# A change to a kernel

A Trainium2 kernel in raw Bass. Each change is traced through the code before it is run; then its result is given, and at the end why.

## The inputs

From the reference program:

~~~python
D_MODEL = 1024
BATCH = 1
SEQ = 1024
DEPTH = 2
DEC_BATCH = 8
DEC_SEQ = 16
PAST_LEN = 512
CHUNK = 64
N_MIXERS = 2
N_A = (DEPTH + 1) // 2
N_B = DEPTH // 2
A_HEADS = 16
A_KV_HEADS = 4
A_HEAD_DIM = D_MODEL // A_HEADS
A_GROUP = A_HEADS // A_KV_HEADS
IDX_HEADS = 8
IDX_DIM = 64
TOPK_MAX = 256
Q_BLOCK = 128
A_SPLITS = [A_HEADS * A_HEAD_DIM, A_KV_HEADS * A_HEAD_DIM, A_KV_HEADS * A_HEAD_DIM,
            IDX_HEADS * IDX_DIM, IDX_DIM, IDX_HEADS]
A_IN = sum(A_SPLITS)
GLA_HEADS = 4
GLA_DK = D_MODEL // 2 // GLA_HEADS
GLA_DV = D_MODEL // GLA_HEADS
GLA_RANK = 16
GLA_TAU = 16.0
GLA_CHUNK = 64
B_SPLITS = [GLA_HEADS * GLA_DK, GLA_HEADS * GLA_DK, GLA_HEADS * GLA_DV, D_MODEL, GLA_RANK]
B_IN = sum(B_SPLITS)
D_FF = 4 * D_MODEL
EPS = 1e-6
kernel_name = 'dsa_gla_streaming_encoder_step'
_drawn_inputs = setup_inputs
def setup_inputs(seed: int = 0) -> dict:
    key = jax.random.key(seed)
    ks = jax.random.split(key, 20)
    f32 = jnp.float32
    nrm = lambda k, shp, s: jax.random.normal(k, shp, f32) * s
    return {
        'x_prompt': nrm(ks[0], (BATCH, SEQ, D_MODEL), 1.0),
        'x_sample': nrm(ks[1], (DEC_BATCH, DEC_SEQ, D_MODEL), 1.0),
        'cache_k': nrm(ks[2], (N_A, DEC_BATCH, PAST_LEN, A_KV_HEADS, A_HEAD_DIM), 1.0),
        'cache_v': nrm(ks[3], (N_A, DEC_BATCH, PAST_LEN, A_KV_HEADS, A_HEAD_DIM), 1.0),
        'cache_kidx': nrm(ks[4], (N_A, DEC_BATCH, PAST_LEN, IDX_DIM), 1.0),
        'state_gla': nrm(ks[5], (N_B, DEC_BATCH, GLA_HEADS, GLA_DK, GLA_DV), 1.0),
        'norm_mix': 1.0 + nrm(ks[6], (DEPTH, D_MODEL), 0.01),
        'norm_ffn': 1.0 + nrm(ks[7], (DEPTH, D_MODEL), 0.01),
        'norm_final': 1.0 + nrm(ks[8], (D_MODEL,), 0.01),
        'a_w_in': nrm(ks[9], (N_A, D_MODEL, A_IN), D_MODEL ** -0.5),
        'a_w_o': nrm(ks[10], (N_A, A_HEADS * A_HEAD_DIM, D_MODEL), (A_HEADS * A_HEAD_DIM) ** -0.5),
        'b_w_in': nrm(ks[11], (N_B, D_MODEL, B_IN), D_MODEL ** -0.5),
        'b_w_a2': nrm(ks[12], (N_B, GLA_RANK, GLA_HEADS * GLA_DK), GLA_RANK ** -0.5),
        'b_b_a': nrm(ks[13], (N_B, GLA_HEADS * GLA_DK), 0.1),
        'b_norm': 1.0 + nrm(ks[14], (N_B, GLA_DV), 0.01),
        'b_w_o': nrm(ks[15], (N_B, GLA_HEADS * GLA_DV, D_MODEL), (GLA_HEADS * GLA_DV) ** -0.5),
        'ffn_w_up': nrm(ks[16], (DEPTH, D_MODEL, D_FF), D_MODEL ** -0.5),
        'ffn_w_down': nrm(ks[17], (DEPTH, D_FF, D_MODEL), D_FF ** -0.5),
    }
def setup_inputs(seed=0):
    import zlib
    import numpy as np
    out = dict(_drawn_inputs(seed))
    spreads = {}
    factors = {}
    for name, (base, spread) in spreads.items():
        noise = np.random.default_rng([zlib.crc32(name.encode()), seed]).standard_normal(out[name].shape)
        drawn = base * np.exp(spread * noise) if base else spread * noise
        out[name] = __import__('jax').numpy.asarray(drawn.astype(out[name].dtype))
    for name, factor in factors.items():
        out[name] = (out[name] * factor).astype(out[name].dtype)
    return out
~~~

## The kernel

This version passes the check below. Parts that the changes do not touch are left out, as marked.

~~~python
from contextlib import ExitStack
import numpy as np
import concourse.bass as bass
from concourse import mybir
F32 = mybir.dt.float32
F32R = mybir.dt.float32r
U32 = mybir.dt.uint32
BF16 = mybir.dt.bfloat16
F16 = mybir.dt.float16
ACT = mybir.ActivationFunctionType
ALU = mybir.AluOpType
AX = mybir.AxisListType
P = 128
D = 1024
KB = D // P
# ... lines 16 to 18 left out
TOK = NT * P
GRP = 3
NG = NT // GRP
GW = GRP * P
# ... lines 23 to 27 left out
GH, DK, DV, RANK = 4, 128, 256, 16
# ... lines 29 to 31 left out
CW = 256
# ... lines 33 to 40 left out
class Block:
    ended = []
    def __init__(self, nc, name):
        self.nc, self.name, self.ctx, self.sems = nc, name, ExitStack(), []
# ... lines 45 to 54 left out
    def sb(self, name, shape, dt=F32):
        return self.ctx.enter_context(self.nc.sbuf_tensor(f"{self.name}_{name}", shape, dt))
    def ps(self, name, shape, dt=F32):
        return self.ctx.enter_context(self.nc.psum_tensor(f"{self.name}_{name}", shape, dt))
    def sem(self, name):
        self.sems.append(self.nc.alloc_semaphore(f"{self.name}_{name}"))
        return self.sems[-1]
class TwoSlots:
    def __init__(self, *slots):
        self.slots = slots
    def __getitem__(self, at):
        return self.slots[at[1]][(at[0],) + tuple(at[2:])]
class Shared:
    def __init__(self, nc, ctx, name, ident, weights=True, raw0=None):
        def sb(what, shape, dt=F32):
            return ctx.enter_context(nc.sbuf_tensor(f"{name}_{what}", shape, dt))
        self.ident, self.sb = ident, sb
        self.xhi, self.xlo = sb("xT_hi", [P, KB, TOK], F32R), sb("xT_lo", [P, KB, TOK], F32R)
        if raw0 is not None:
            self.raw0 = raw0
        if weights:
            self.add_weights(first_raw=raw0 is not None)
# ... lines 77 to 80 left out
        sb = self.sb
# ... lines 82 to 86 left out
            self.whi, self.wlo = (TwoSlots(z, sb(f"w_{what}1", [P, KB, CW], F32R)) for z, what in ((self.hi0, "hi"), (self.lo0, "lo")))
        else:
            self.whi, self.wlo = sb("w_hi", [P, 2, KB, CW], F32R), sb("w_lo", [P, 2, KB, CW], F32R)
class TokenStage:
    XS = 4
    def __init__(self, b, sh, tag="", src_dram=None, src_sb=None, ready=None, gamma=None, y=None, order=None, banks=None, there=(), last_stored=None, u=None, junk=None, g=None):
        self.b, self.sh, self.src_dram, self.src_sb, self.gamma, self.y = b, sh, src_dram, src_sb, gamma, y
        self.ready = ready
        self.normed = gamma is not None
        self.order = order if order is not None else range(NT)
        self.tile_in = [b.sem(f"{tag}tile_in{i}") for i in range(self.XS)]
        if src_dram is not None:
            self.x = TwoSlots(*there, *(b.sb(f"{tag}x_in{i}", [P, D]) for i in range(len(there), self.XS)))
        self.there, self.last_stored = len(there), last_stored
        if y is None:
            self.psT = banks if banks is not None else b.ps(tag + "psT", [P, 2, 512])
            self.ring = self.psT.shape[1]
        else:
            self.stored = [b.sem(tag + "y_stored0"), b.sem(tag + "y_stored1")]
        if self.normed:
            self.junk = junk if junk is not None else b.sb(tag + "sq_junk", [P, D])
            self.g = g if g is not None else b.sb(tag + "gamma", [P, D])
            self.ss, self.ms, self.rstd = b.sb(tag + "sumsq", [P, NT]), b.sb(tag + "meansq", [P, NT]), b.sb(tag + "rstd", [P, NT])
            self.mhalf = b.sb(tag + "mhalf", [P, 1])
            self.u = u if u is not None else b.sb(tag + "u", [P, 2, D])
            self.gamma_in, self.sumsq_ready = b.sem(tag + "gamma_in"), b.sem(tag + "sumsq_ready")
            self.mhalf_ready, self.ms_ready, self.rstd_ready = b.sem(tag + "mhalf_ready"), b.sem(tag + "ms_ready"), b.sem(tag + "rstd_ready")
            self.u_ready = b.sem(tag + "u_ready")
        self.t_done, self.hi_done, self.lo_done = b.sem(tag + "t_done"), b.sem(tag + "thi_done"), b.sem(tag + "tlo_done")
# ... lines 116 to 185 left out
    def pe_transpose(self, e, t):
# ... lines 187 to 190 left out
        src = self.u[:, t % 2, :] if self.normed else self.tile(t)
# ... lines 192 to 199 left out
    def sp_store(self, e, t):
        e.wait_ge(self.u_ready, t + 1)
        e.dma_start(self.y(t), self.u[:, t % 2, :]).then_inc(self.stored[t % 2], 16)
# ... lines 203 to 207 left out
TERMS = ((0, 0), (0, 1), (1, 0))
def low_half(e, lo, raw, hi, parts=4):
    n = lo.shape[1] // parts
    for i in range(parts):
        part = slice(n * i, n * (i + 1))
        last = e.tensor_tensor(lo[:, part], raw[:, part], hi[:, part], ALU.subtract)
    return last
def wide_of(z):
# ... lines 216 to 223 stand in the diff
        self.pre = pre
        if banks is None:
            self.acc = b.ps("acc", [P, self.NA, 512])
# ... lines 227 to 230 left out
            own = b.sb("stage", [P, NB - (last_slot is not None), width])
# ... lines 232 to 236 left out
        self.whi_done, self.wlo_done = b.sem("whi_done"), b.sem("wlo_done")
        self.first, self.loaded = not preset, loaded
# ... lines 239 to 241 left out
        self.unit_done, self.unit_out, self.next_done = b.sem("unit_done"), b.sem("unit_out"), b.sem("next_done")
# ... lines 243 to 245 left out
        self.stored = [last_slot[1] if i == self.late else b.sem(f"stored{i}") for i in range(NB)]
# ... lines 247 to 249 left out
            self.res = b.sb("residual", [P, NB, self.cw])
        self.units = units = []
        orders = orders or {}
        for ci, c in enumerate(chunks):
            M = c["w"].shape[1]
            if c["form"] == "T":
                us = [dict(c=ci, g=g, j=j, m=min(P, M - j), n=GW) for g in orders.get(ci, range(NG)) for j in range(0, M, P)]
            else:
# ... lines 258 to 265 stand in the diff
            u["sig_before"] = x
        self.of = [[u for u in units if u["c"] == ci] for ci in range(len(chunks))]
# ... lines 268 to 273 left out
            self.n_stores.append(n)
# ... lines 275 to 281 stand in the diff
        return ci
    def first_part(self, r):
        return (slice(None), self.slot(0), slice(KB // 2 * r, KB // 2 * (r + 1)), slice(0, self.width(0)))
# ... lines 285 to 290 left out
    def act_first_hi(self, act, parts=(0, 1)):
        for r in parts:
            if not self.loaded:
                act.wait_ge(self.w0_in[r], 16)
            act.activation(self.sh.whi[self.first_part(r)], self.sh.raw[self.first_part(r)], ACT.Copy).then_inc(self.w0hi_done, 1)
    def dve_first_lo(self, dve, parts=(0, 1)):
        for r in parts:
            dve.wait_ge(self.w0hi_done, r + 1)
# ... lines 299 to 317 stand in the diff
        if ci >= 2:
# ... lines 319 to 325 stand in the diff
        low_half(e, self.sh.wlo[:, self.slot(ci), :, 0:M], self.sh.raw[:, self.slot(ci), :, 0:M],
                 self.sh.whi[:, self.slot(ci), :, 0:M].bitcast(F32), parts).then_inc(self.wlo_done, 1)
    def sp_load_res(self, sp, u):
        if self.residual is not None:
            if u["i"] >= self.NB:
                sp.wait_ge(self.unit_out, u["i"] - self.NB + 1)
# ... lines 332 to 334 left out
    def sp_store(self, sp, u):
        if u["stores"]:
            sp.wait_ge(self.unit_out, u["i"] + 1)
        for dst, view in u["stores"]:
            sp.dma_start(dst, view(self.stage[:, u["i"] % self.NB, :])).then_inc(self.stored[u["i"] % self.NB], 16)
# ... lines 340 to 352 stand in the diff
                sp.wait_ge(self.stored[s], self.n_stores[s])
    def pe_unit(self, pe, u):
        i, NA = u["i"], self.NA
        if u is self.of[u["c"]][0] and u["c"] > 0:
            pe.wait_ge(self.wlo_done, self.splits(u["c"]))
        if i >= NA:
            pe.wait_ge(self.unit_out, i - NA + 1)
        s, last, n = self.slot(u["c"]), KB * len(TERMS) - 1, 0
        w, x = (self.sh.whi, self.sh.wlo), (self.sh.xhi, self.sh.xlo)
        for k in range(KB):
            if i == 0 and self.first and k % (KB // 2) == 0:
                pe.wait_ge(self.w0lo_done, k // (KB // 2) + 1)
            for a, c in TERMS:
                if u["form"] == "T":
                    mm = pe.matmul(self.acc[0:u["m"], i % NA, 0:GW], w[a][:, s, k, u["j"]:u["j"] + u["m"]],
                                   x[c][:, k, u["g"] * GW:(u["g"] + 1) * GW], start=(n == 0), stop=(n == last))
                else:
                    mm = pe.matmul(self.acc[:, i % NA, 0:u["n"]], x[c][:, k, u["t"] * P:(u["t"] + 1) * P],
# ... lines 371 to 391 stand in the diff
            pe.wait_ge(self.wlo_done, self.splits(len(self.chunks)))
        pe.wait_ge(self.unit_out, i - self.NA + 1)
        s, last, n = self.slot(len(self.chunks)), KB * len(TERMS) - 1, 0
        w, xT = (self.sh.whi, self.sh.wlo), (self.sh.xhi, self.sh.xlo)
# ... lines 396 to 417 left out
    def act_sigmoid(self, act, u):
        i, s = u["i"], u["i"] % self.NB
        act.wait_ge(self.unit_done, i + 1 - self.pre)
        if i >= self.NB:
            act.wait_ge(self.unit_out, i - self.NB + 1)
        act.activation(self.sig[:, s, 0:u["n"]], self.acc[:, i % self.NA, 0:u["n"]], ACT.Sigmoid).then_inc(self.sig_done, 1)
# ... lines 424 to 430 stand in the diff
            if self.residual is not None:
                dve.wait_ge(self.res_in[s], 16 * (i // self.NB + 1))
                dve.tensor_tensor(cols, src, self.res[:, s, 0:n], ALU.add).then_inc(self.unit_out, 1)
            else:
                dve.tensor_tensor(cols, src, cols, ALU.add).then_inc(self.unit_out, 1)
        elif u["op"] == "silu":
            dve.wait_ge(self.sig_done, u["sig_before"] + 1)
            dve.tensor_tensor(self.stage[rows, s, 0:n], src, self.sig[rows, s, 0:n], ALU.mult).then_inc(self.unit_out, 1)
        elif u["op"] == "copy":
            dve.tensor_copy(self.stage[rows, s, 0:n], src).then_inc(self.unit_out, 1)
        else:
            dve.tensor_scalar(self.stage[rows, s, 0:n], src, u["op"], None, ALU.mult).then_inc(self.unit_out, 1)
# ... lines 443 to 451 stand in the diff
        for n in runs:
            now, us = us[:n], us[n:]
            out += [(0, u) for u in now] + [(1, u) for u in now]
        assert not us
        return out
# ... lines 457 to 462 left out
    def missing(self, hi):
        return hi > self.halves or (hi == self.halves and self.next_w is None)
    def whole(self, z, hi):
        return z[:, self.slot(hi), :, :]
    def sp_load_w(self, sp, hi):
        if self.missing(hi):
# ... lines 469 to 476 stand in the diff
    def act_w_hi(self, act, hi):
        if self.missing(hi):
            return
        loads = self.loads_before(hi) + 1 - self.there * (hi % 2)
        if loads:
            act.wait_ge(self.w_in[hi % 2], 16 * loads)
        if hi >= 2 and hi % 2 == 0:
            act.wait_ge(self.first_done, hi // 2)
        elif hi >= 2:
            act.wait_ge(self.unit_done, self.of[hi // 2 - 1][-1]["i"] + 1)
        act.activation(self.whole(self.sh.whi, hi), self.whole(self.sh.raw, hi), ACT.Copy).then_inc(self.whi_done, 1)
# ... lines 488 to 494 stand in the diff
        if x == 0:
            pe.wait_ge(self.wlo_done, self.halves)
        pe.wait_ge(self.unit_out, max(u["i"] for u in self.units if u["i"] % self.NA == x) + 1)
        s, last, n = self.slot(self.halves), KB * len(TERMS) - 1, 0
        w, xT = (self.sh.whi, self.sh.wlo), (self.sh.xhi, self.sh.xlo)
# ... lines 500 to 504 left out
        mm.then_inc(self.next_done, 1)
# ... lines 506 to 513 stand in the diff
        n, last = 0, self.KH * len(TERMS) - 1
        for k in range(self.KH):
# ... lines 516 to 520 left out
                n += 1
        if r == 1:
# ... lines 523 to 528 stand in the diff
        G = len(groups)
        gm = Wide(b, sh, groups, not loaded, h=h, residual=residual, next_w=next_w, loaded=loaded, orders={0: order} if order else None,
                  banks=banks, begun=begun, there=int(src_dram is None))
# ... lines 532 to 535 left out
        last = {u["t"]: u for u in gm.of[-1]}
        tail = TokenStage(b, sh, tag="next_", src_sb=h, ready=lambda e, t: e.wait_ge(gm.unit_out, last[t]["i"] + 1),
                          gamma=next_gamma, banks=st.psT if st else None)
        steps = [gm.steps(0, (3, 3, 3) if st else (4, 2, 3))] + [gm.steps(g) for g in range(1, G)]
        last_first = [u[-1] for u in gm.of]
        with b.program() as block:
# ... lines 542 to 609 left out
            def _(dve):
# ... lines 611 to 617 left out
                for g in range(G):
                    for r, u in steps[g]:
# ... lines 620 to 623 left out
                        if r == 1:
# ... lines 625 to 629 left out
                            if g < G - 1 and u is gm.of[g][-1]:
                                gm.make_w_lo(dve, 2 * g + 3)
                tail.dve_norm(dve, NT - 1)
                tail.dve_lo(dve, NT - 2)
# ... lines 634 to 643 stand in the diff
                b.sems.append(last_stored[0])
        if next_gamma is not None:
            last = {u["t"]: u for u in gm.of[-1]}
            tail = TokenStage(b, sh, tag="next_", src_sb=h, ready=lambda e, t: e.wait_ge(gm.unit_out, last[t]["i"] + 1),
                              gamma=next_gamma, banks=st.psT if st else None)
        spilled = b.sem("spilled") if spill else None
        kept = b.sem("kept") if keep else None
        ident_in = b.sem("ident_in") if ident_table is not None else None
        NCH = len(chunks)
# ... lines 653 to 656 left out
        with b.program() as block:
            @block.sync
            def _(sp):
                if st:
                    st.load(sp, 0)
                    if ident_table is not None:
                        sp.dma_start(sh.ident[:, :], ident_table).then_inc(ident_in, 16)
# ... lines 664 to 666 left out
                    gm.sp_first_w(sp)
                if st:
# ... lines 669 to 674 stand in the diff
                if NCH > 1 or next_w is not None:
                    gm.sp_load_w(sp, 1)
                if st:
                    for t in range(6, NT):
                        st.load(sp, t)
                if tail:
# ... lines 681 to 693 stand in the diff
                    sp.wait_ge(spilled, 16 * len(spill))
            @block.scalar
            def _(act):
# ... lines 697 to 716 left out
                for ci in range(1, NCH + 1):
                    if ci >= 2:
                        gm.act_w_hi(act, ci)
# ... lines 720 to 725 stand in the diff
                        if t >= 2:
# ... lines 727 to 742 left out
            def _(pe):
                if st:
# ... lines 745 to 747 left out
                    for t in range(NT):
                        for x in range(NT):
                            if t == max(x - 1, int(st.normed and x == 1)) and x > 0:
                                st.pe_transpose(pe, x)
# ... lines 752 to 761 stand in the diff
                        tail.pe_transpose(pe, u["t"] - 2)
                if tail:
                    tail.wait_ready(pe, GRP)
                    gm.pe_next_unit(pe, follow, 0)
# ... lines 766 to 771 stand in the diff
            @block.vector
            def _(dve):
                if st:
# ... lines 775 to 787 left out
                    for u in head_units[NT - 3:]:
                        gm.dve_evacuate(dve, u)
                elif not preset:
# ... lines 791 to 796 stand in the diff
                        tail.dve_norm(dve, u["t"] - 1)
                    if u["t"] >= 2:
                        tail.dve_lo(dve, u["t"] - 2)
                if tail:
# ... lines 801 to 807 stand in the diff
    NCH = FF // (FC * P)
# ... lines 809 to 815 left out
    S_END = DU * (NCH - 1)
# ... lines 817 to 839 left out
    with Block(nc, name) as b:
# ... lines 841 to 847 left out
        R = [block_of(sh.raw, r, half) for r in range(2) for half in range(2)]
# ... lines 849 to 873 left out
        copied, summed = b.sem("copied"), b.sem("summed")
# ... lines 875 to 877 left out
        dn_done, added, next_done = b.sem("dn_done"), b.sem("added"), b.sem("next_done")
# ... lines 879 to 889 left out
        X_OF = (streamed, X11, X12, streamed, X22, [xs[:, 0, :, :], xs[:, 1, :, :]], streamed)
# ... lines 891 to 1606 left out
    def __init__(self, b, score, done=None):
        self.score, self.top8 = score, b.sb("top8", [P, 8])
        self.top8_done, self.replaced, self.bias_done = b.sem("top8_done"), b.sem("replaced"), b.sem("bias_done")
        self.rounds = 0
        self.done = dict(done or {})
# ... lines 1612 to 1626 left out
    def __init__(self, b, score, y):
        self.score, self.y = score, y
        n = len(SEARCHED)
        self.f, self.zero = b.sb("probe", [P, n], U32), b.sb("zero", [P, n], U32)
        self.least, self.balance, self.accept = (b.sb(x, [P, n]) for x in ("least", "balance", "accept"))
        self.signs = b.sb("signs", [P, n, SEQ], BF16)
        self.begun, self.least_set = b.sem("begun"), b.sem("least_set")
        self.probed, self.balanced = b.sem("probed"), b.sem("balanced")
        self.judged, self.stepped, self.settled = b.sem("judged"), b.sem("stepped"), b.sem("settled")
# ... lines 1636 to 1674 left out
    def __init__(self, b, score, y):
        self.score, self.y = score, y
        self.sums, self.rank, self.mark = b.sb("found_sums", [P, SEQ]), b.sb("found_rank", [P, SEQ], F16), b.sb("found_mark", [P, SEQ], BF16)
        self.above, self.count, self.accept, self.need = (b.sb(f"found_{x}", [P, 1]) for x in ("above", "count", "accept", "need"))
        self.done, self.bias_done, self.n = b.sem("found_done"), b.sem("found_bias_done"), 0
# ... lines 1680 to 1722 left out
        gm = Gemm(b, sh, chunks, True, slot0, acc_ring=2, orders={len(chunks) - 1: (2, 0, 1)}, banks=banks, pre=2,
                  last_slot=(oT, last_stored, last_at))
# ... lines 1725 to 1731 left out
        slot = b.ps("slot", [P, 2, 2, 512])
# ... lines 1733 to 1743 left out
        summed, s_score_out = b.sem("summed"), b.sem("s_score_out")
# ... lines 1745 to 1751 left out
        plan, units = [], list(gm.units[FIRST:])
        rounds = [t for t in CHOICE if t not in SEARCHED for _ in range(ROUNDS)]
        bits = list(range(BITS + 1))
        steps = [[("s_new", 0, 0), ("s_turn", 0, 0)]]
# ... lines 1756 to 1832 left out
        for kind, x, ih in plan:
# ... lines 1834 to 2129 left out
    key_bank, prep_bank, bank_of, banks = {}, {}, {}, 1
# ... lines 2131 to 2144 left out
        first = start_of[SAMPLE] // GH4
# ... lines 2146 to 2187 left out
        slot = b.ps("slot", [P, 2, 2, 512])
# ... lines 2189 to 2547 left out
def project_and_level_phase(nc, name, sh, chunks, slot0, qT, kT, aT, w_a2, b_a, masks, starts, ends, A_d, qe_d, kdT_d, v, early, banks, last_slot):
    HW = GH * P
# ... lines 2550 to 2556 stand in the diff
        az, ez, lz = b.sb("az", [P, HW]), b.sb("ez", [P, HW]), b.sb("lz", [P, HW])
        la, bcum = b.sb("la", [P, HW]), b.sb("b", [P, 2, HW])
# ... lines 2559 to 2562 left out
        G = b.ps("G", [P, 2, 512])
# ... lines 2564 to 2579 left out
        product_list = [(t, i) for t in range(NT) for i in [NL] + levels_of(t)]
        lev_no = {x: n for n, x in enumerate(level_list)}
# ... lines 2582 to 2588 stand in the diff
        def unit():
            if units:
# ... lines 2591 to 2618 left out
        def halves(x, w):
            return x.rearrange("p (n two w) -> p n two w", two=2, w=w)
        with b.program() as block:
            @block.sync
            def _(sp):
# ... lines 2624 to 2634 left out
                    sp.dma_start(k[:, i, :, :], kT[:, cols].rearrange("(h p) n -> p h n", p=P)).then_inc(in_qk[i], 16)
                sp.dma_start(wa[0:RANK, :], w_a2).then_inc(wa_in, 16)
# ... lines 2637 to 2643 stand in the diff
                def load_early():
                    for stored in (A_stored, qe_stored, kdT_stored):
                        sp.wait_ge(stored[0], 16)
                        sp.wait_ge(stored[1], 16)
# ... lines 2648 to 2653 left out
                for kind, x, *more in plan:
# ... lines 2655 to 2661 left out
                    elif kind == "store":
                        i, rows = x % 2, slice(x * P, (x + 1) * P)
# ... lines 2664 to 2745 left out
                        mm.then_inc(kd_turned, 1)
# ... lines 2747 to 2754 stand in the diff
                        if t is gm.of[t["c"]][-1]:
                            gm.act_w_hi(act, 2 * t["c"] + more[0] + 2)
# ... lines 2757 to 2794 left out
            def _(dve):
                dve.wait_ge(const_in, 16 * 2)
                for kind, t, *more in plan:
# ... lines 2798 to 2819 left out
                    elif kind == "product":
# ... lines 2821 to 2827 left out
                            dve.tensor_tensor(dst, g, mk, ALU.mult).then_inc(g_out, 1)
# ... lines 2829 to 2836 stand in the diff
                        if t >= 1:
# ... lines 2838 to 2847 left out
def state_phase(nc, name, sh, A_d, qe_d, kdT_d, v, g, ends, b_norm, state, stream_of, prompt_state, sample_state, next_w, early, next_acc, g_stored):
    dS = next_acc[:, :, :].rearrange("p b (h n) -> p (b h) n", n=DV)
    HW = GH * P
    R = 3
# ... lines 2852 to 2861 left out
    with Block(nc, name) as b:
        rows, bn, mhalf = b.sb("rows", [P, DEC_B]), b.sb("bn", [P, DV]), b.sb("mhalf", [P, GH])
# ... lines 2864 to 2873 left out
        next_hi, next_lo, next_done = b.sem("next_hi"), b.sem("next_lo"), b.sem("next_done")
# ... lines 2875 to 3124 left out
def encoder(nc, x_prompt, x_sample, cache_k, cache_v, cache_kidx, state_gla, norm_mix, norm_ffn, norm_final,
# ... lines 3126 to 3138 left out
        return nc.dram_tensor(name, (rows, cols), F32, kind="Internal").ap()
    qT, qiT, wt, o = dram("qT", D, TOK), dram("qiT", IH * ID, TOK), dram("wt", TOK, IH), dram("o", TOK, D)
    gq, gk, ga = dram("gq", GH * DK, TOK), dram("gk", GH * DK, TOK), dram("ga", RANK, TOK)
    gv, gg, hd = dram("gv", TOK, D), dram("gg", TOK, D), dram("hd", TOK, D)
    x_sums = dram("x_sums", 3 * P, D // 2 // P * (TOK // 2))
    A_d, qe_d, kdT_d = dram("A", TOK, GH * P), dram("qe", TOK, GH * P), dram("kdT", TOK, GH * P)
    def either(p, s):
# ... lines 3146 to 3152 stand in the diff
        return lambda u: f(u) + g(u)
    def chunk(w, c0, n, form, op, out):
        return dict(w=w[:, c0:c0 + n], form=form, op=op, out=out)
    Block.ended = []
    with ExitStack() as ctx:
        ident = ctx.enter_context(nc.sbuf_tensor("ident", [P, P], F32))
        tile_of = lambda d: (lambda t: d[t * P:(t + 1) * P, :])
        QW, KW, IW = HEADS * HD, KVH * HD, IH * ID
        w0 = a_w_in[0]
        tail = A_IN - CW
        first = [chunk(w0, tail, CW, "N", "copy",
                       both(to_N(either(ki_p, ki_s), 0, ID, CW - IH - ID), to_N(tile_of(wt), 0, IH, CW - IH)))]
        first += [chunk(w0, QW + 2 * KW + c, CW, "T", "copy", to_T(qiT, c)) for c in range(0, IW, CW)]
        rest = [chunk(w0, QW, CW, "N", "copy", to_N(either(k_p, k_s))),
# ... lines 3167 to 3169 left out
        with ExitStack() as scope:
            score = scope.enter_context(nc.sbuf_tensor("score", [P, SCORE_AT[NT_P]], F32))
            s_bias = scope.enter_context(nc.sbuf_tensor("s_bias", [P, PAST + DEC_T], BF16))
            found = scope.enter_context(nc.sbuf_tensor("found", [P, len(SEARCHED)], U32))
            pre = [scope.enter_context(nc.sbuf_tensor(f"pre_{what}", [P, n], F32))
                   for what, n in (("k", PAST // P * KVH * HD), ("nk", 3 * KVH * HD), ("q", DEC_B * (P + DEC_T)))]
            oT = scope.enter_context(nc.sbuf_tensor("oT", [P, 4 * P], F32))
            n_rest = sum(NT if c["form"] == "N" else NG * CW // P for c in rest)
            q_last, o_last = nc.alloc_semaphore("q_last_stored"), nc.alloc_semaphore("o_last_stored")
            with ExitStack() as inner:
                sh = Shared(nc, inner, "proj0", ident)
                acc2 = inner.enter_context(nc.psum_tensor("acc2", [P, 2, 512], F32))
                acc2 = [acc2[:, i, :] for i in range(2)]
                assert sum(NT if c["form"] == "N" else NG * c["w"].shape[1] // P for c in first) % 4 == 1
                gemm_phase(nc, "proj0a", sh, first, src_dram=either(xp, xs), gamma=norm_mix[0], next_w=rest[0]["w"], ident_table=ident_table,
                           banks=[None, *acc2, None], follow="N",
                           keep=[(pre[0][:, :].rearrange("p (t r d) -> p t r d", t=NT_P, r=2)[:, :, r, :],
                                  ki_p.rearrange("(t p) c -> p t c", p=P)) for r in range(2)])
                begun = project_and_score_phase(nc, "proj0b", sh, rest, len(first) % 2, qiT, wt, score,
# ... lines 3189 to 3191 left out
            spare_x = spare_2.enter_context(nc.sbuf_tensor("spare_x", [P, 2 * D], F32, side="right"))
            ot_last = spare_2.enter_context(nc.sbuf_tensor("ot_last", [P, D], F32, side="right"))
            q_stores = 16 * ((n_rest - 1) // Gemm.NB + 1)
            attention_phase(nc, "att", ident, qT, k_p, v_p, score, c_k, c_v, k_s, v_s, s_bias, o, found, begun,
                            *pre, spare_w, spare_x, a_w_o[0][0:D // 2, 0:D // 2], oT, (q_last, q_stores), ot_last, o_last)
        w1 = b_w_in[0]
# ... lines 3198 to 3204 stand in the diff
        ends = ctx.enter_context(nc.sbuf_tensor("ends", [P, GH * (NT_P + DEC_B)], F32))
        with ExitStack() as scope:
# ... lines 3207 to 3209 left out
            with ExitStack() as inner:
                h = inner.enter_context(nc.sbuf_tensor("h0", [P, NT, D], F32))
                out_phase(nc, "out0", sh, [chunk(a_w_o[0], c, D // 2, "N", "resid", None) for c in range(0, D, D // 2)],
                          either(xp, xs), h, ffn_w_up[0][:, 0:CW], norm_ffn[0], src_dram=tile_of(o), loaded=True, order=ATT_ORDER,
                          there=[spare_x[:, i * D:(i + 1) * D] for i in range(2)], banks=ring,
# ... lines 3215 to 3221 stand in the diff
            gg_last = spare_3.enter_context(nc.sbuf_tensor("gg_last", [P, WW], F32, side="right"))
            early = [[z[:, i * HK:(i + 1) * HK] for z in (early_0, early_1)] for i in range(3)] + [[early_0[:, 3 * HK:]]]
            g_last, n_rest1 = nc.alloc_semaphore("g_last_stored"), NT * len(rest)
# ... lines 3225 to 3227 left out
        sh = Shared(nc, ctx, "end", ident, weights=False)
# ... lines 3229 to 3235 left out
        sh.add_weights(first_raw=True, split=True)
# ... lines 3237 to 3239 left out
        mlp_phase(nc, "mlp1", sh, h, ffn_w_up[1], ffn_w_down[1], norm_final, x_sums, y=either(yp, ys), banks=[acc_e[:, 0, :], acc_e[:, 1, :], None, None, None, None],
                  pre=2, s_hi=early_0[:, KB * CW:KB * CW + 4 * P].rearrange("p (f n) -> p f n", f=4).bitcast(F32R))
# ... lines 3242 to 3262 left out
~~~

## The check

Each version is built for the chip and then run in the instruction-level simulator with its race detector on. The run must end, and the outputs must be finite and agree with the reference within bounds. A version can fail by a data race, a semaphore race, a deadlock, NaN or inf, wrong values, a read of memory that it has not written, or a refusal by the build. The simulator fills memory that was never written with NaN and refuses most reads of bytes that still belong to an earlier tile.

## Change 1, to the kernel above

~~~diff
--- before.py
+++ after.py
@@ -216,8 +216,8 @@
     return z.rearrange("p k c -> p (k c)").rearrange("p (k c) -> p k c", k=KB // 2)
 class Gemm:
     NB = 4
-    def __init__(self, b, sh, chunks, preset, slot0=0, h=None, residual=None, next_w=None, acc_ring=4, loaded=False, orders=None, banks=None, pre=0, last_slot=None, next_wide=False):
-        self.next_wide = next_wide
+    def __init__(self, b, sh, chunks, preset, slot0=0, h=None, residual=None, next_w=None, acc_ring=4, loaded=False, orders=None, banks=None, pre=0, last_slot=None, next_halves=()):
+        self.next_halves = list(next_halves)
         self.b, self.sh, self.chunks, self.preset, self.h, self.residual = b, sh, chunks, preset, h, residual
         self.next_w, self.slot0 = next_w, slot0
         NB, self.NA = self.NB, acc_ring
@@ -258,8 +258,6 @@
                 us = [dict(c=ci, g=t // GRP, t=t, m=P, n=M) for t in orders.get(ci, range(NT))]
             for u in us:
                 u["i"], u["op"], u["form"] = len(units), c["op"], c["form"]
-                u["narrow"] = c["form"] == "T" and M <= 32
-                u["p0"] = 32 * u["g"] if u["narrow"] else 0
                 u["stores"] = c["out"](u) if c["out"] else []
                 units.append(u)
         for x, u in enumerate(u for u in units if u["op"] == "silu"):
@@ -275,7 +273,12 @@
     def slot(self, ci):
         return (self.slot0 + ci) % 2
     def width(self, ci):
-        return CW if ci == len(self.chunks) else self.chunks[ci]["w"].shape[1]
+        return CW if ci >= len(self.chunks) else self.chunks[ci]["w"].shape[1]
+    def following(self, ci):
+        return self.next_halves[ci - len(self.chunks)] if self.next_halves else self.next_w
+    def missing(self, ci):
+        n = len(self.next_halves) or int(self.next_w is not None)
+        return ci >= len(self.chunks) + n
     def loads_before(self, ci):
         return ci // 2 - (ci % 2 == 0)
     def splits(self, ci):
@@ -299,19 +302,19 @@
             dve.tensor_tensor(self.sh.wlo[self.first_part(r)], self.sh.raw[self.first_part(r)],
                               self.sh.whi[self.first_part(r)].bitcast(F32), ALU.subtract).then_inc(self.w0lo_done, 1)
     def sp_load_w(self, sp, ci):
-        if ci > len(self.chunks) or (ci == len(self.chunks) and self.next_w is None):
+        if self.missing(ci):
             return
-        src = self.next_w if ci == len(self.chunks) else self.chunks[ci]["w"]
+        src = self.following(ci) if ci >= len(self.chunks) else self.chunks[ci]["w"]
         if ci == 2 and self.first:
             sp.wait_ge(self.w0lo_done, 2)
         elif ci > 2:
             sp.wait_ge(self.wlo_done, self.splits(ci - 2))
         dst = self.sh.raw[:, self.slot(ci), :, 0:self.width(ci)]
-        if ci == len(self.chunks) and self.next_wide:
+        if ci >= len(self.chunks) and self.next_halves:
             dst = wide_of(dst)
         sp.dma_start(dst, src.rearrange("(k p) n -> p k n", p=P)).then_inc(self.w_in[ci % 2], 16)
     def act_w_hi(self, act, ci):
-        if ci > len(self.chunks) or (ci == len(self.chunks) and self.next_w is None):
+        if self.missing(ci):
             return
         M = self.width(ci)
         act.wait_ge(self.w_in[ci % 2], 16 * (self.loads_before(ci) + 1))
@@ -319,7 +322,7 @@
             act.wait_ge(self.unit_done, self.of[ci - 2][-1]["i"] + 1 - self.pre)
         act.activation(self.sh.whi[:, self.slot(ci), :, 0:M], self.sh.raw[:, self.slot(ci), :, 0:M], ACT.Copy).then_inc(self.whi_done, 1)
     def make_w_lo(self, e, ci, parts=4):
-        if ci > len(self.chunks) or (ci == len(self.chunks) and self.next_w is None):
+        if self.missing(ci):
             return
         M = self.width(ci)
         e.wait_ge(self.whi_done, self.splits(ci))
@@ -340,13 +343,15 @@
     def sp_first_res(self, sp):
         for u in self.units[:self.NB]:
             self.sp_load_res(sp, u)
-    def sp_chunks(self, sp):
+    def sp_chunks(self, sp, after):
         for ci in range(len(self.chunks)):
             self.sp_load_w(sp, ci + 2)
             for u in self.of[ci]:
                 self.sp_store(sp, u)
                 if u["i"] + self.NB < len(self.units):
                     self.sp_load_res(sp, self.units[u["i"] + self.NB])
+                if u["i"] in after:
+                    after[u["i"]](sp)
     def sp_end(self, sp):
         for s in range(self.NB):
             if self.n_stores[s] and s != self.late:
@@ -371,21 +376,17 @@
                                    w[a][:, s, k, 0:u["n"]], start=(n == 0), stop=(n == last))
                 n += 1
         mm.then_inc(self.unit_done, 1)
-    def pe_narrow(self, pe, us):
-        i0, NA = us[0]["i"], self.NA
-        pe.wait_ge(self.wlo_done, self.splits(us[0]["c"]))
-        if us[-1]["i"] >= NA:
-            pe.wait_ge(self.unit_out, us[-1]["i"] - NA + 1)
-        assert us[0]["c"] == len(self.chunks) - 1
-        s, last, n = self.slot(us[0]["c"]), KB * 2 - 1, 0
-        for k in range(KB):
-            for x in (self.sh.xhi, self.sh.xlo):
-                for u in us:
-                    mm = pe.matmul(self.acc[u["p0"]:u["p0"] + u["m"], u["i"] % NA, 0:GW], self.sh.raw[:, s, k, 0:u["m"]],
-                                   x[:, k, u["g"] * GW:(u["g"] + 1) * GW].bitcast(F32), start=(n == 0), stop=(n == last))
-                    if n == last:
-                        mm.then_inc(self.unit_done, 1)
+    def pe_next_first(self, pe, x):
+        if x == 0:
+            pe.wait_ge(self.wlo_done, self.splits(len(self.chunks)))
+        pe.wait_ge(self.unit_out, max(u["i"] for u in self.units if u["i"] % self.NA == x) + 1)
+        s, last, n = self.slot(len(self.chunks)), KB // 2 * len(TERMS) - 1, 0
+        w, xT = [wide_of(z[:, s, :, :]) for z in (self.sh.whi, self.sh.wlo)], (self.sh.xhi, self.sh.xlo)
+        for k in range(KB // 2):
+            for a, c in TERMS:
+                mm = pe.matmul(self.acc[:, x, :], xT[c][:, k, x * P:(x + 1) * P], w[a][:, k, :], start=(n == 0), stop=False)
                 n += 1
+        mm.then_inc(self.next_done, 1)
     def pe_next_unit(self, pe, form, x):
         i = len(self.units) + x
         if x == 0:
@@ -424,7 +425,7 @@
     def dve_evacuate(self, dve, u):
         self.wait_unit(dve, u)
         i, m, n, s = u["i"], u["m"], u["n"], u["i"] % self.NB
-        rows = slice(u["p0"], u["p0"] + m)
+        rows = slice(0, m)
         src = self.acc[rows, i % self.NA, 0:n]
         if u["op"] == "resid":
             cols = self.h[:, u["t"], u["c"] * n:(u["c"] + 1) * n]
@@ -443,9 +444,9 @@
 class Wide(Gemm):
     KH = KB // 2
     def __init__(self, b, sh, groups, preset, slot0=0, h=None, residual=None, next_w=None, loaded=False, orders=None,
-                 banks=None, begun=0, last_slot=None, there=0):
+                 banks=None, begun=0, last_slot=None, there=0, split=0):
         super().__init__(b, sh, groups, preset, slot0, h, residual, next_w, loaded=loaded, orders=orders, banks=banks, last_slot=last_slot)
-        self.begun, self.halves, self.there = begun, 2 * len(groups), there
+        self.begun, self.halves, self.there, self.split = begun, 2 * len(groups), there, split
         self.first_done = b.sem("first_done")
     def steps(self, g, runs=(3, 3, 3)):
         us, out = list(self.of[g]), []
@@ -469,8 +470,8 @@
             return
         if hi == 2 and self.first:
             sp.wait_ge(self.w0lo_done, 2)
-        elif hi > 2:
-            sp.wait_ge(self.wlo_done, hi - 2)
+        elif hi - 2 > self.split:
+            sp.wait_ge(self.wlo_done, hi - 2 - self.split)
         dst = self.whole(self.sh.raw, hi)
         sp.dma_start(dst if hi == self.halves else wide_of(dst), self.source(hi).rearrange("(k p) n -> p k n", p=P))\
             .then_inc(self.w_in[hi % 2], 16)
@@ -488,7 +489,7 @@
     def make_w_lo(self, e, hi, parts=1):
         if self.missing(hi):
             return
-        e.wait_ge(self.whi_done, hi)
+        e.wait_ge(self.whi_done, hi - self.split)
         low_half(e, self.whole(self.sh.wlo, hi), self.whole(self.sh.raw, hi),
                  self.whole(self.sh.whi, hi).bitcast(F32), parts).then_inc(self.wlo_done, 1)
     def pe_next_unit(self, pe, x):
@@ -506,8 +507,8 @@
     def pe_step(self, pe, r, u):
         i, NA, g = u["i"], self.NA, u["c"]
         hi = 2 * g + r
-        if u is self.of[g][0] and hi > 0:
-            pe.wait_ge(self.wlo_done, hi)
+        if u is self.of[g][0] and hi > self.split:
+            pe.wait_ge(self.wlo_done, hi - self.split)
         if r == 0 and i >= NA:
             pe.wait_ge(self.unit_out, i - NA + 1)
         w, x = (wide_of(self.whole(self.sh.whi, hi)), wide_of(self.whole(self.sh.wlo, hi))), (self.sh.xhi, self.sh.xlo)
@@ -523,6 +524,38 @@
             mm.then_inc(self.unit_done, 1)
         elif u is self.of[g][-1]:
             mm.then_inc(self.first_done, 1)
+RANKS_AFTER = 11
+class Ranks:
+    STEP = 32
+    def __init__(self, b, sh, w, out):
+        self.sh, self.w, self.out = sh, w, out
+        self.raw, self.x = b.sb("rank_raw", [P, KB, RANK]), b.sb("rank_x", [P, KB, TOK])
+        self.acc, self.stage = b.ps("rank_acc", [P, 512]), b.sb("rank_stage", [NG * self.STEP, GW])
+        self.loaded, self.whole = b.sem("rank_in"), b.sem("rank_whole")
+        self.summed, self.evacuated, self.stored = b.sem("rank_summed"), b.sem("rank_out"), b.sem("rank_stored")
+    def sp_load(self, sp):
+        sp.dma_start(self.raw[:, :, :], self.w.rearrange("(k p) n -> p k n", p=P)).then_inc(self.loaded, 16)
+    def dve_whole(self, dve, k):
+        dve.tensor_tensor(self.x[:, k, :], self.sh.xhi[:, k, :].bitcast(F32), self.sh.xlo[:, k, :].bitcast(F32), ALU.add).then_inc(self.whole, 1)
+    def pe_products(self, pe):
+        pe.wait_ge(self.loaded, 16)
+        for k in range(KB):
+            pe.wait_ge(self.whole, k + 1)
+            for g in range(NG):
+                mm = pe.matmul(self.acc[self.STEP * g:self.STEP * g + RANK, 0:GW], self.raw[:, k, :],
+                               self.x[:, k, g * GW:(g + 1) * GW], start=(k == 0), stop=(k == KB - 1))
+        mm.then_inc(self.summed, 1)
+    def dve_evacuate(self, dve):
+        dve.wait_ge(self.summed, 1)
+        for g in range(NG):
+            rows = slice(self.STEP * g, self.STEP * g + RANK)
+            dve.tensor_copy(self.stage[rows, :], self.acc[rows, 0:GW]).then_inc(self.evacuated, 1)
+    def sp_store(self, sp):
+        sp.wait_ge(self.evacuated, NG)
+        for g in range(NG):
+            sp.dma_start(self.out[:, g * GW:(g + 1) * GW], self.stage[self.STEP * g:self.STEP * g + RANK, :]).then_inc(self.stored, 16)
+    def sp_end(self, sp):
+        sp.wait_ge(self.stored, 16 * NG)
 def out_phase(nc, name, sh, groups, residual, h, next_w, next_gamma, src_dram=None, loaded=False, order=None, there=(), banks=None,
               begun=0, last_stored=None):
     with Block(nc, name) as b:
@@ -634,10 +667,11 @@
                 tail.dve_lo(dve, NT - 1)
                 dve.wait_ge(gm.next_done, 2)
 def gemm_phase(nc, name, sh, chunks, preset=False, slot0=0, src_dram=None, gamma=None, residual=None, h=None, next_w=None,
-               next_gamma=None, spill=(), loaded=False, order=None, there=(), banks=None, pre=0, follow=None, last_stored=None, ident_table=None, keep=(), next_wide=False):
+               next_gamma=None, spill=(), loaded=False, order=None, there=(), banks=None, pre=0, follow=None, last_stored=None, ident_table=None, keep=(), next_halves=(), ranks=None):
     with Block(nc, name) as b:
         st = tail = None
-        gm = Gemm(b, sh, chunks, preset, slot0, h, residual, next_w, loaded=loaded, orders={0: order} if order else None, banks=banks, pre=pre, next_wide=next_wide)
+        gm = Gemm(b, sh, chunks, preset, slot0, h, residual, next_w, loaded=loaded, orders={0: order} if order else None, banks=banks, pre=pre, next_halves=next_halves)
+        rk = Ranks(b, sh, *ranks) if ranks else None
         if src_dram is not None:
             st = TokenStage(b, sh, src_dram=src_dram, gamma=gamma, banks=b.ps("psT", [P, 4, 512]), order=order, there=there, last_stored=last_stored)
             if last_stored is not None:
@@ -669,6 +703,8 @@
                     for t in range(1, 4):
                         st.load(sp, t)
                 gm.sp_first_res(sp)
+                if rk:
+                    rk.sp_load(sp)
                 if st:
                     for t in range(4, 6):
                         st.load(sp, t)
@@ -681,13 +717,15 @@
                     tail.load_gamma(sp)
                 for dst, src in spill:
                     sp.dma_start(dst, src).then_inc(spilled, 16)
-                gm.sp_chunks(sp)
+                gm.sp_chunks(sp, {RANKS_AFTER: rk.sp_store} if rk else {})
                 if keep:
                     for u in gm.of[0]:
                         sp.wait_ge(gm.stored[u["i"] % gm.NB], u["stored_before"] + 16 * len(u["stores"]))
                 for dst, src in keep:
                     sp.dma_start(dst, src).then_inc(kept, 16)
                 gm.sp_end(sp)
+                if rk:
+                    rk.sp_end(sp)
                 if keep:
                     sp.wait_ge(kept, 16 * len(keep))
                 if spill:
@@ -720,6 +758,8 @@
                     if chunks[ci - 1]["op"] == "silu":
                         for u in gm.of[ci - 1]:
                             gm.act_sigmoid(act, u)
+                for ci in range(NCH + 1, NCH + len(next_halves)):
+                    gm.act_w_hi(act, ci)
                 if tail:
                     for t in range(NT):
                         tail.act_sumsq(act, t)
@@ -752,10 +792,9 @@
                         st.wait_ready(pe, t + 1)
                         gm.pe_unit(pe, head_units[t])
                 for u in body_units:
-                    if not u["narrow"]:
-                        gm.pe_unit(pe, u)
-                    elif u is gm.of[u["c"]][0]:
-                        gm.pe_narrow(pe, gm.of[u["c"]])
+                    gm.pe_unit(pe, u)
+                    if rk and u["i"] == RANKS_AFTER:
+                        rk.pe_products(pe)
                 for u in tail_units:
                     gm.pe_unit(pe, u)
                     if u["t"] >= 2:
@@ -766,6 +805,9 @@
                     tail.pe_transpose(pe, NT - 2)
                     tail.pe_transpose(pe, NT - 1)
                     gm.pe_next_unit(pe, follow, 1)
+                elif next_halves:
+                    gm.pe_next_first(pe, 0)
+                    gm.pe_next_first(pe, 1)
                 elif follow:
                     gm.pe_next_unit(pe, follow, 0)
                     gm.pe_next_unit(pe, follow, 1)
@@ -791,6 +833,13 @@
                     gm.dve_first_lo(dve)
                 for u in gm.units[:pre] + body_units:
                     gm.dve_evacuate(dve, u)
+                    if rk and 2 <= u["i"] < 2 + KB:
+                        rk.dve_whole(dve, u["i"] - 2)
+                    if rk and u["i"] == RANKS_AFTER:
+                        rk.dve_evacuate(dve)
+                for ci in range(NCH + 1, NCH + len(next_halves)):
+                    dve.wait_ge(gm.wlo_done, ci - 1)
+                    gm.make_w_lo(dve, ci, 1)
                 for u in tail_units:
                     gm.dve_evacuate(dve, u)
                     if u["t"] >= 1:
@@ -801,7 +850,7 @@
                     tail.dve_norm(dve, NT - 1)
                     tail.dve_lo(dve, NT - 2)
                     tail.dve_lo(dve, NT - 1)
-                if follow:
+                if follow or next_halves:
                     dve.wait_ge(gm.next_done, 2)
 def mlp_phase(nc, name, sh, h, w_up, w_down, next_gamma, x_sums, next_w=None, y=None, banks=None, pre=0, s_hi=None):
     FC, W2, TB = 4, D // 2, NT_P // 2
@@ -2550,7 +2599,7 @@
     NL = len(LEVELS)
     XR = 3
     with Block(nc, name) as b:
-        gm = Wide(b, sh, chunks, True, slot0, banks=banks, last_slot=last_slot)
+        gm = Wide(b, sh, chunks, True, slot0, banks=banks, last_slot=last_slot, begun=2, there=1, split=1)
         mask, start = b.sb("mask", [P, NL + 1, P]), b.sb("start", [P, 2, HW])
         wa, a = b.sb("wa", [RANK + 1, HW]), b.sb("a", [RANK + 1, 2, P])
         q, k = b.sb("q", [P, 2, GH, P]), b.sb("k", [P, 2, GH, P])
@@ -2582,7 +2631,7 @@
         g_no = {x: m for m, x in enumerate(product_list)}
         last_lev = {t: lev_no[t, levels_of(t)[-1]] for t in range(NT)}
         last_g = {t: g_no[t, levels_of(t)[-1]] for t in range(NT)}
-        units = [x for g in range(len(chunks)) for x in gm.steps(g, (3, 3, 3) if g else (4, 2, 3))]
+        units = [x for g in range(len(chunks)) for x in gm.steps(g, (3, 3, 3) if g else (4, 2, 3))][gm.begun:]
         plan = []
         def step(*what):
             plan.append(what)
@@ -2637,7 +2686,7 @@
                 sp.dma_start(wa[RANK:RANK + 1, :], b_a.rearrange("(a n) -> a n", a=1)).then_inc(wa_in, 16)
                 sp.wait_ge(ones_done, 1)
                 load(0)
-                gm.sp_load_w(sp, 1)
+                gm.sp_load_w(sp, 2)
                 sp.dma_start(start[:, :, :], starts.rearrange("(a r) n -> a r n", a=1).broadcast_to([P, 2, HW])).then_inc(const_in, 16)
                 sp.dma_start(mask[:, :, :], masks.rearrange("l s t -> s l t")).then_inc(const_in, 16)
                 load(1)
@@ -2747,8 +2796,6 @@
             @block.scalar
             def _(act):
                 for kind, t, *more in plan:
-                    if kind == "decay" and t == 2:
-                        gm.act_w_hi(act, 1)
                     if kind == "unit":
                         if more[0] == 1:
                             gm.act_evacuate(act, t)
@@ -2829,8 +2876,6 @@
                         else:
                             dve.wait_ge(g_out, m)
                             dve.copy_predicated(dst, mk.bitcast(U32), g).then_inc(g_out, 1)
-                    elif kind == "decay" and t == 2:
-                        gm.make_w_lo(dve, 1)
                     elif kind == "unit" and t is gm.of[t["c"]][-1]:
                         gm.make_w_lo(dve, 2 * t["c"] + more[0] + 2)
                     elif kind == "to_end":
@@ -3146,7 +3191,7 @@
         return lambda t: p[t * P:(t + 1) * P, :] if t < NT_P else s[:, :]
     def to_T(dst, r0, cols=CW):
         return lambda u: [(dst[r0 + u["j"]:r0 + u["j"] + u["m"], u["g"] * GW:(u["g"] + 1) * GW],
-                           lambda s, p0=u["p0"], m=u["m"]: s[p0:p0 + m, :])]
+                           lambda s, m=u["m"]: s[0:m, :])]
     def to_N(tile, c0=0, n=CW, s0=0):
         return lambda u: [(tile(u["t"])[:, c0:c0 + n], lambda s: s[:, s0:s0 + n])]
     def both(f, g):
@@ -3198,7 +3243,6 @@
         HK = GH * DK
         first = [chunk(w1, c, CW, "T", DK ** -0.5, to_T(gq, c)) for c in range(0, HK, CW)]
         first += [chunk(w1, HK + c, CW, "T", "copy", to_T(gk, c)) for c in range(0, HK, CW)]
-        first += [chunk(w1, 2 * HK + 2 * D, RANK, "T", "copy", to_T(ga, 0))]
         WW = D // 2
         rest = [chunk(w1, 2 * HK + c, WW, "N", "copy", to_N(tile_of(gv), c, WW)) for c in range(0, D, WW)]
         rest += [chunk(w1, 2 * HK + D + c, WW, "N", "copy", to_N(tile_of(gg), c, WW)) for c in range(0, D, WW)]
@@ -3215,7 +3259,8 @@
                           last_stored=(o_last, 16 * (KVH // 2 * 2 * (HEADS // KVH) + 4)))
                 spare_2.close()
                 mlp_phase(nc, "mlp0", sh, h, ffn_w_up[0], ffn_w_down[0], norm_mix[1], x_sums, next_w=first[0]["w"], banks=[*ring[:3], None, None, None], pre=2)
-                gemm_phase(nc, "proj1a", sh, first, preset=True, next_w=rest[0]["w"][0:WW, :], next_wide=True,
+                gemm_phase(nc, "proj1a", sh, first, preset=True, next_halves=[rest[0]["w"][WW * r:WW * (r + 1), :] for r in range(2)],
+                           ranks=(w1[:, 2 * HK + 2 * D:2 * HK + 2 * D + RANK], ga),
                            spill=[(tile_of(hd)(t), h[:, t, :]) for t in range(NT)], banks=ring, pre=2)
             early_0 = ctx.enter_context(nc.sbuf_tensor("early_0", [P, 3 * HK + D], F32, side="right"))
             early_1 = spare_3.enter_context(nc.sbuf_tensor("early_1", [P, 3 * HK], F32, side="right"))
~~~

### Trace

1. The diff, hunk by hunk.
   - `Gemm.__init__`: `next_wide` becomes the list `next_halves`.
   - Units lose `narrow` and `p0`.
   - `width`, `following` and `missing` now cover chunk indices past the end.
   - `sp_load_w`, `act_w_hi` and `make_w_lo` use `missing`. They touch `raw`, `whi`, `wlo`, `w_in`, `whi_done` and `wlo_done`.
   - `sp_chunks` takes `after`.
   - `pe_narrow` goes; `pe_next_first` writes `acc` banks 0 and 1 and increments `next_done`.
   - `Wide` gains `split`, shifting its waits on `wlo_done` and `whi_done`.
   - `Ranks` is new: SBUF `rank_raw`, `rank_x`, `rank_stage`, one PSUM bank, six semaphores.
   - `gemm_phase` places the `Ranks` calls and the extra half.
   - The level phase uses `begun=2, there=1, split=1`, loads half 2 first and drops the split of half 1.
   - The encoder drops the rank chunk from `first` and passes `next_halves` and `ranks`.

2. Sizes. NT = 9, TOK = 1152, NG = 3, GW = 384. `first` now has 2 q chunks and 2 k chunks, each 256 wide in form T, so 6 units each and 24 in all. NCH = 4. `rest` has 4 chunks of 512 columns.

3. Loads in proj1a. `sp_chunks` calls `sp_load_w` for ci+2 = 2, 3, 4, 5. `missing(5)` tests 5 >= 4 + 2, false, so both halves load. The source is [512, 512] as k = 4; the destination `raw[:, slot, :, 0:256]` through `wide_of` is [P, 4, 512]. Slots are 0 for ci 4 and 1 for ci 5. Does the load of 5 overwrite `raw` of chunk 3 too early? It waits `wlo_done >= splits(3)`, after the last reader of that raw slot. For other phases with `next_w`, n = 1 and `missing` equals the old test.

4. Split of half 5. ACT runs ci = 5 after its loop. It waits `w_in[1] >= 16 * (2 + 1)` = 48; loads 1, 3, 5 give 48. It then waits `unit_done >= 23 + 1 - 2` = 22, which is every unit PE issues here, so no product still reads `whi` slot 1. DVE waits `wlo_done >= 4`, then `whi_done` for chunk 5, then writes `wlo` slot 1. The body of `splits` is `return ci`. With one increment per chunk after the preset one it is ci, and the literal `ci - 1` = 4 agrees with that.

5. Can the fifth `wlo_done` increment, from DVE, mix with the earlier four, whose caller is left out? The wait `dve.wait_ge(gm.wlo_done, ci - 1)` puts it after all four. PE's wait for 4 in `pe_next_first` therefore cannot be met early.

6. `pe_next_first`. For x = 0 the highest unit with i % 4 == 0 is 20, so the wait is 21; for x = 1 it is unit 21, wait 22. Both banks are evacuated first. It runs 12 matmuls over k = 0..3, `start` at n = 0, `stop=False`, with `xT` tile x and `wide_of(...)[:, k, :]` of 512 columns: one full bank, as form N needs. DVE finishes its loop without needing `next_done`, then waits for 2. No cycle arises.

7. `Ranks` order. DVE sums `x` for k = 0..7 after evacuating units 2..9. PE reaches `pe_products` after unit 11; its last `whole` wait is 8. Those sums need units only up to 9, which precede. DVE waits `summed` after evacuating unit 11; PE sets it before unit 12. SP at unit 11 waits `evacuated >= 3`, then proceeds to load chunk 4. From SP, PE's rank work needs only `loaded`, whose DMA SP issued before the loop. The chain ends.

8. Rank PSUM. Outputs sit on partitions 0-15, 32-47, 64-79 of one bank. Three accumulation groups are open at once, each with `start=(k == 0)`. Does one clear another? The Trainium skill's PSUM page gives the zero region as the bank times the written 32-partition quadrants, and the three quadrants differ. `summed` rides only on the last matmul; the TensorE page says matmuls complete in program order. DVE reads only after it, and no other engine touches this bank.

9. Rank values and operands. hi + lo restores x in fp32, with both inputs starting at partition 0. `raw` [128, 16] and `x` [128, 384] are both fp32, with 384 columns within a bank. `rank_stage` is [96, 384], written on the rows later stored. Stores target `ga[:, 384g:384g+384]`, 16 rows each. Three DMAs share `stored`, but the only wait is for the full 48, so no partial count is trusted.

10. Space in proj1a, bytes per partition: xhi and xlo 73728; raw, whi, wlo 49152; h0 36864; stage about 6144 to 8192; ident and ends 768. That is about 168.7 thousand. `Ranks` adds 36864 + 512 + 1536 = 38912, total about 207.6 thousand against the SBUF page's about 208 KiB. The gap to the page's figure is near 5 KiB. In bytes with the larger stage: 73728 + 49152 + 36864 + 8192 + 768 + 38912 = 207616. Allocations in lines left out could matter, but none printed is live there; `spare_2` is closed and `early_0` comes later.

11. Level phase counts. Units start as (0,u0), (0,u1), (0,u2), (0,u3), (1,u0)...; `[gm.begun:]` drops exactly the two begun ones. Half 1 needs `hi > 1` to wait: none. Half 2 waits `wlo_done >= 1`, the first increment of that phase. `act_w_hi(2)`: 0 + 1 - 0 = 1 load. Half 3: 1 + 1 - 1 = 1 load on `w_in[1]`. Half 5: 2 loads. All match with the load of half 1 gone. `make_w_lo(2)` waits `whi_done >= 1`.

12. Raw reuse there. Halves 2 and 3 load with no wait, over raw slots whose splits finished in the previous phase. Half 4 waits `wlo_done >= 1`, half 5 waits 2; both name the former occupant. ACT's overwrite of `whi` for half 2 waits `first_done >= 1`, set by (0,u8), still in the list.

13. Is the DVE write of `wlo` for half 5 complete before the level phase reads it? No semaphore in proj1a waits for count 5, so it rests on the block's end. The tail of `out_phase` leaves `dve_lo(NT - 1)` to the same end of block, because the next units there read only the first tokens. The ending itself is in lines left out.

14. Other unseen lines: the SP trigger for `sp_load_w` in the level plan, and the slot and banks passed there. Replacing `sp_load_w(sp, 1)` by `(sp, 2)` fits a trigger on the dropped step (0,u0). No printed line contradicts this.

15. Weighing. No printed line shows a fault. The riskiest new access is the level phase's unguarded read of half 1 and of banks 0 and 1. Its counts close by `hi > self.split` and `[gm.begun:]`, and the banks by `unit_out` 21 and 22. The remaining risks are space and the unseen call. The forecast is a pass.

Verdict before the run: it passes the check (chance of passing: 83 in 100).

### Result

The version passed the check. It also gave the right result on a Trainium2 chip.

## Why change 1 passed

A near version failed with a semaphore race:

~~~text
SemaphoreRace: DVE (I-14469) increments semaphore 139:proj1a_wlo_done from 4 to 5 and is not ordered after PE (I-14342)'s wait for it >= 4, which can be met by Pool (I-13754) (incremented it to 4) and also by this update: on hardware the wait may pass after either.
~~~

From that version to this one:

~~~diff
--- before.py
+++ after.py
@@ -839,4 +839,5 @@
                         rk.dve_evacuate(dve)
                 for ci in range(NCH + 1, NCH + len(next_halves)):
+                    dve.wait_ge(gm.wlo_done, ci - 1)
                     gm.make_w_lo(dve, ci, 1)
                 for u in tail_units:
~~~

The place most likely to break is the second early half, index 5, sharing `wlo_done` with half 4. `pe_next_first` waits for `self.splits(len(self.chunks))`, which the near version's message shows as >= 4. That count must mean the low part of half 4 is written.

The message shows that Pool makes the increment to 4, while the new loop makes half 5's split on DVE. DVE's split waits for `whi_done` of half 5. ACT reaches that after the load of half 5, which needs `wlo_done` only at `self.splits(ci - 2)`, that is 3, and after `unit_done` 22. None of this waits for Pool's split of half 4. Without an order, DVE's increment could supply the fourth count, and PE could read an unfinished `wlo` slot 0.

The near version lacks only `dve.wait_ge(gm.wlo_done, ci - 1)` and failed on exactly this pair. With ci = 5 the line waits for 4, so the four earlier increments precede DVE's, and only the one that the message gives to Pool can bring the count to 4. The rule, that an increment which a wait does not count but which could stand in for one that it counts must be ordered after that wait or after the increments it counts, fits the message; the counts come from the code. The chip run of this version also gave the right result. The near version on a chip: not run.

The trace in hindsight. The forecast was right. Step 5 decided it: it asked whether the fifth increment could mix with the earlier four and closed that with the wait for 4. The final weighing named the level phase's read of half 1 as riskiest instead, though the near version failed at step 5's place.

Step 1 is false in "six semaphores": `Ranks` allocates five, `rank_in`, `rank_whole`, `rank_summed`, `rank_out` and `rank_stored`.

The message's >= 4 confirms step 4's `splits(4)`. Steps 10, 13 and 14 rested on unseen allocations, the block's end and the load trigger in the level plan. The pass settles that the build found space and that the checker found no fault in the hand-over of half 5 or in the later loads.

To carry over. When a change adds a split on another engine that increments a semaphore already counted by a waiter, check that the new increment is ordered after that wait or after the increments that the wait counts, so that it cannot stand in for a split that is not done.
